# A change to a kernel

A Trainium2 kernel in raw Bass. Each change is traced through the code before it is run; then its result is given, and at the end why.

## The inputs

From the reference program:

~~~python
D_MODEL = 1024
BATCH = 1
SEQ = 1024
DEPTH = 2
GRID_W = 64
CTX_LEN = 256
HEAD_DIM = 64
BLOCK = 128
EPS = 1e-6
ROPE_BASE = 10000.0
DIFF_HEADS = 4
DIFF_V = 2 * HEAD_DIM
SWA_Q_HEADS = 8
SWA_KV_HEADS = 2
SWA_GROUP = SWA_Q_HEADS // SWA_KV_HEADS
WINDOW = 128
MLA_HEADS = 8
MLA_Q_LORA = 512
MLA_KV_LORA = 256
MLA_NOPE = 64
MLA_ROPE = 32
MLA_QK = MLA_NOPE + MLA_ROPE
MLA_V = 64
NA_HEADS = 8
NA_ROWS_MAX = 8
NA_COLS = 16
D_FF = 4 * D_MODEL
N_EVEN = (DEPTH + 1) // 2
N_ODD = DEPTH // 2
EVEN_SPLITS = (DIFF_HEADS * 2 * HEAD_DIM, DIFF_HEADS * 2 * HEAD_DIM, DIFF_HEADS * DIFF_V,
               SWA_Q_HEADS * HEAD_DIM, SWA_KV_HEADS * HEAD_DIM, SWA_KV_HEADS * HEAD_DIM)
ODD_SPLITS = (MLA_Q_LORA, MLA_KV_LORA, MLA_ROPE,
              NA_HEADS * HEAD_DIM, NA_HEADS * HEAD_DIM, NA_HEADS * HEAD_DIM)
EVEN_IN = sum(EVEN_SPLITS)
ODD_IN = sum(ODD_SPLITS)
MIX_OUT = DIFF_HEADS * DIFF_V + SWA_Q_HEADS * HEAD_DIM
kernel_name = 'hybrid_diffusion_prefix_trunk'
~~~

The reference program's inputs, by name, type and shape:

~~~text
x: float32 [1, 1024, 1024]
c: float32 [1, 1024]
ctx: float32 [1, 256, 1024]
c_ctx: float32 [1024]
ada_w: float32 [2, 1024, 6144]
ada_b: float32 [2, 6144]
norm1_g: float32 [2, 1024]
norm2_g: float32 [2, 1024]
w_out: float32 [2, 1024, 1024]
mlp_w1: float32 [2, 1024, 4096]
mlp_w2: float32 [2, 4096, 1024]
ev_w_in: float32 [1, 1024, 2304]
diff_q_g: float32 [1, 64]
diff_k_g: float32 [1, 64]
diff_lam: float32 [1, 4, 64]
diff_subln_g: float32 [1, 128]
swa_q_g: float32 [1, 64]
swa_k_g: float32 [1, 64]
swa_sink: float32 [1, 8]
od_w_in: float32 [1, 1024, 2336]
mla_qa_g: float32 [1, 512]
mla_kva_g: float32 [1, 256]
mla_wq_up: float32 [1, 512, 768]
mla_wkv_up: float32 [1, 256, 1024]
mla_q_g: float32 [1, 96]
mla_k_g: float32 [1, 96]
na_q_g: float32 [1, 64]
na_k_g: float32 [1, 64]
na_rpb: float32 [1, 8, 15, 31]
~~~

## The kernel

This version passes the check below. Parts that the changes do not touch are left out, as marked.

~~~python
from collections import namedtuple
from contextlib import ExitStack, contextmanager
import math
import numpy as np
import concourse.bass as bass
from concourse import mybir
ALU = mybir.AluOpType
ACT = mybir.ActivationFunctionType
AX = mybir.AxisListType
F32 = mybir.dt.float32
F32R = mybir.dt.float32r
P = 128
D_MODEL = 1024
KT = D_MODEL // P
SEQ = 1024
CTX = 256
TOK = SEQ + CTX
NT = TOK // P
LT = SEQ // P
GRID_W = 64
HD = 64
# ... lines 22 to 28 left out
SBUF_END = 229344
VECTORS = 6
RAW_SLOTS = 6
SLICE = 4
MLA_HEADS, MLA_QK, MLA_NOPE, MLA_ROPE, MLA_V = 8, 96, 64, 32, 64
MLA_QL, MLA_KVL = 512, 256
NA_HEADS, NA_COLS, NA_ROWS = 8, 16, 8
RPB_R, RPB_C = 2 * NA_ROWS - 1, 2 * NA_COLS - 1
PADW = 2 * GRID_W - 1
def f32(ap):
    return ap.bitcast(F32)
class Phases:
    def __init__(self, nc):
        self.nc, self.before, self.kept = nc, None, []
    @contextmanager
    def phase(self, name, sems):
        st = ExitStack()
# ... lines 46 to 49 left out
        self.before = (st, s)
# ... lines 51 to 54 left out
    def end(self):
        with self.nc.Block() as block:
            @block.sync
            def _(sp):
                self.clear_before(sp)
                for sem in self.kept:
                    sp.sem_clear(sem)
        self.before[0].close()
class Ahead:
    def __init__(self, k, st, name, end):
        self.k, self.name, self.end = k, name, end
        self.near, self.far, self.bias, self.tab = [st.enter_context(k.nc.semaphore(f"{name}_{n}")) for n in ("near", "far", "bias", "tab")]
        k.phases.kept += [self.near, self.far, self.bias, self.tab]
    def tile(self, name, shape, dt=F32):
        self.end -= 4 * math.prod(shape[1:])
        assert self.end % 32 == 0
        return self.k.nc.alloc_sbuf_tensor_at(f"{self.name}_{name}", shape, dt, offset=self.end)
class RowsAhead:
    def __init__(self, k, st, name, layer, first):
        n_tok = TOK if layer == 0 else SEQ
        self.k, self.layer, self.first = k, layer, first
        self.offset = next_free(k.nc) + 8 * n_tok * (KT + FFC // P) + 3 * 8 * KT * P
        self.rows = k.nc.alloc_sbuf_tensor_at(f"{name}_rows", [P, 4, KT // 2 * P], F32, offset=self.offset)
        self.loaded = st.enter_context(k.nc.semaphore(f"{name}_loaded"))
# ... lines 79 to 82 left out
class HeadAhead(Ahead):
    def __init__(self, k, st, name, end, loader, table, sink=None, bias=None):
        super().__init__(k, st, name, end)
        self.loader, self.bias_loader, self.table, self.sink = loader, bias, table, sink
        self.mtab = self.tile("mtab", [P, 6, P])
        self.sinks = self.tile("sinks", [P, NA_HEADS]) if sink is not None else None
        self.q, self.k_ = self.tile("q", [2 * HD, 1, TOK], F32R), self.tile("k", [2 * HD, 1, TOK], F32R)
# ... lines 90 to 95 stand in the diff
        flat = self.table.rearrange("p m c -> p (m c)") if len(self.table.shape) == 3 else self.table
        sp.dma_start(self.mtab[:].rearrange("p m c -> p (m c)")[:, 0:flat.shape[1]], flat).then_inc(self.tab, 16)
        self.loader(sp, 0, 0, (self.q[:], self.k_[:], None, self.q_ext[0:HD], self.k_ext[0:HD]), self.near, self.far)
        if self.bias_loader is not None:
            self.bias_loader(sp, 0, 0, self.raw[:], self.rawT[:], self.bias)
class DiffAhead(Ahead):
    def __init__(self, k, st, name, end):
# ... lines 103 to 108 stand in the diff
        for part in range(2):
            for half in range(2):
                sp.dma_start(f32(self.k0[half * HD:(half + 1) * HD, part]), k.qkA[8, part * HD:(part + 1) * HD]).then_inc(self.near, 16)
        sp.dma_start(f32(self.q[1][:]), k.qkA[1]).then_inc(self.far, 16)
        sp.dma_start(self.v[:], k.vA.rearrange("(t p) d -> p t d", p=P)[:, :, 0:2 * HD]).then_inc(self.far, 16)
class ProjectionStart:
    def __init__(self, k, st, name, layer, w_in, col0, raw_at, h_at):
        nc = k.nc
        self.raw_at, self.h_at, self.slots = raw_at, h_at, RAW_SLOTS
        self.raw = nc.alloc_sbuf_tensor_at(f"{name}_wraw", [P, RAW_SLOTS, 512], F32, offset=raw_at)
# ... lines 119 to 121 left out
        self.weights, self.tile = [st.enter_context(nc.semaphore(f"{name}_{n}")) for n in ("weights", "tile")]
        k.phases.kept += [self.weights, self.tile]
    def load_weights(self, sp):
        for x in range(RAW_SLOTS):
            sp.dma_start(self.raw[:, x], self.w[x]).then_inc(self.weights, 16)
# ... lines 127 to 136 left out
        self.raw = [[q_raw[:, f, 0] for f in range(KT - 1)] + [rest[:, KT * w:KT * w + MLA_QL]],
                    [rest[:, f * w:(f + 1) * w] for f in range(KT)]]
# ... lines 139 to 152 left out
def next_free(nc):
    return -(-nc.sbuf_base // 32) * 32
def token_chunks(n):
    return [(c, min(512, n - c)) for c in range(0, n, 512)]
def shape_constants():
    out = {}
    def rope(rot):
# ... lines 160 to 163 left out
        ar, ac = row[:, None] * freqs, col[:, None] * freqs
# ... lines 165 to 175 left out
    before, after = np.where(c >= q, 0, MASKED), np.where(c <= q, 0, MASKED)
# ... lines 177 to 180 left out
    first, last = np.zeros((2, P, P), np.float32)
# ... lines 182 to 186 left out
class Core:
    def __init__(self, nc, st, ins, out):
        self.nc, self.ins, self.out = nc, ins, out
        self.phases = Phases(nc)
        def sb(name, shape, dt=F32):
            return st.enter_context(nc.sbuf_tensor(name, shape, dt))
# ... lines 193 to 204 left out
        self.qkA = dram("qkA", [16, P, TOK])
# ... lines 206 to 213 left out
        self.mix = [dram(f"mix{i}", [TOK, D_MODEL]) for i in range(2)]
        self.bias = dram("rpb_bias", [GRID_W, NA_HEADS * RPB_R, GRID_W])
        self.biasT = dram("rpb_biasT", [GRID_W, RPB_R + 1, NA_HEADS, GRID_W])
class ProjectionAhead:
    def __init__(self, k, name, n_cols, units, prepared):
# ... lines 219 to 221 left out
        def tile(nm, shape, dt=F32):
            t = nc.alloc_sbuf_tensor_at(f"{name}_{nm}", shape, dt, offset=self.end)
            self.end += 4 * math.prod(shape[1:])
            assert self.end % 32 == 0
            return t
        self.wh, self.wl = tile("wh", [P, KT, n_cols], F32R), tile("wl", [P, KT, n_cols], F32R)
        self.raw_at = self.end
        self.raw, self.h = tile("wraw", [P, RAW_SLOTS, 512]), tile("hfull", [P, KT, P])
# ... lines 230 to 235 left out
        first, last = units[0], units[-1]
# ... lines 237 to 239 left out
    def hold(self, nc, st, name):
        assert next_free(nc) == self.base
        st.enter_context(nc.sbuf_tensor(f"{name}_held", [P, (self.end - nc.sbuf_base) // 4], F32))
# ... lines 243 to 254 left out
def opening(k, w_in, col0, made):
# ... lines 256 to 259 left out
    with k.phases.phase("open", names) as s, ExitStack() as st:
        made.hold(nc, st, "open")
        def sb(name, shape, dt=F32):
            return st.enter_context(nc.sbuf_tensor(name, shape, dt))
        HALF = D_MODEL // 2
        HF, GF = HALF // P, KT // 2
        XB, RAW = 4, RAW_SLOTS
# ... lines 267 to 280 left out
        TB, BB, CB, AB = 0, 4, 5, 6
# ... lines 282 to 294 left out
        with nc.Block() as block:
# ... lines 296 to 484 left out
            def _(dve):
# ... lines 486 to 504 left out
                def vector_part(f):
# ... lines 506 to 509 left out
                    raw = group(on_dve, f // GF)[:, f % GF]
                    for w in range(2):
                        if f == 0:
                            part = nc.vector.tensor_scalar(a_acc[:, w], raw, sil2[:, f, w:w + 1], None, ALU.mult)
                        else:
                            part = nc.vector.scalar_tensor_tensor(out=a_acc[:, w], in0=raw, scalar=sil2[:, f, w:w + 1],
                                                                  in1=a_acc[:, w], op0=ALU.mult, op1=ALU.add)
                        part.then_inc(s.aacc, 1)
                def modulation(n, nth):
# ... lines 519 to 523 left out
                    part = k.ps[:, BB if n == on_dve else CB, 0:2 * HF].rearrange("p (f a) -> p f a", a=2)
# ... lines 525 to 606 left out
def project(k, name, layer, w_in, col0, n_cols, units, keeps_h, sums_at=None, vectors=(), ahead_of=None, made=None,
# ... lines 608 to 624 left out
    RAW, LAG, TB, GC = RAW_SLOTS, 2, 4, 512
# ... lines 626 to 628 left out
    v_width = max(u.v for u in units)
# ... lines 630 to 645 left out
    with k.phases.phase(name, names) as s, ExitStack() as st:
        def sb(nm, shape, dt=F32):
            return st.enter_context(nc.sbuf_tensor(f"{name}_{nm}", shape, dt))
        if made is not None:
            made.hold(nc, st, name)
            assert keeps_h and ropes and made.n_cols == n_cols
            wh, wl, raw, h, hb = made.wh, made.wl, made.raw, made.h, made.hb
            if begins is not None:
                assert (begins.raw_at, begins.h_at) == (made.raw_at, made.h_at)
        elif begun is not None:
            assert ropes and not keeps_h
            wh, wl, raw, hb = sb("wh", [P, KT, n_cols], F32R), sb("wl", [P, KT, n_cols], F32R), begun.raw, begun.hb
# ... lines 658 to 664 left out
        else:
            wh, wl = sb("wh", [P, KT, n_cols], F32R), sb("wl", [P, KT, n_cols], F32R)
            assert begins is None or next_free(nc) == begins.raw_at
            raw = sb("wraw", [P, RAW, 512])
# ... lines 669 to 696 left out
        def stores_landed(sp):
            for p in range(2):
                sp.wait_ge(qd[p], 16 * ((len(head_jobs) + 1 - p) // 2))
                if value_jobs:
                    sp.wait_ge(vd[p], 16 * ((len(value_jobs) + 1 - p) // 2))
                if keeps_h:
                    sp.wait_ge(hs[p], 16 * NT // 2)
        def h_tile(t):
            return f32(hb[:, t % 2].rearrange("p a f q -> p (a f q)"))
        with nc.Block() as block:
# ... lines 707 to 915 left out
            def _(dve):
# ... lines 917 to 965 left out
                def vector_part(a):
# ... lines 967 to 972 left out
                    for w in range(2):
                        here = a_acc[g % ACCS][:, w]
                        if f == 0:
                            part = nc.vector.tensor_scalar(here, raw[:, x % RAW], k.sil2[:, f, w:w + 1], None, ALU.mult)
                        else:
                            part = nc.vector.scalar_tensor_tensor(out=here, in0=raw[:, x % RAW], scalar=k.sil2[:, f, w:w + 1],
                                                                  in1=here, op0=ALU.mult, op1=ALU.add)
                        part.then_inc(s.aacc, 1)
                def vector_sum(g):
                    HF = GC // P
# ... lines 983 to 1057 left out
def project_low_rank(k, name, layer, w_in, q, kv, begun, stores_before):
    nc = k.nc
    H, D, R = MLA_HEADS, MLA_QK, MLA_ROPE
# ... lines 1061 to 1068 left out
    RT = [x.rank // P for x in ranks]
# ... lines 1070 to 1076 left out
    with k.phases.phase(name, names) as s, ExitStack() as st:
        def sb(nm, shape, dt=F32):
            return st.enter_context(nc.sbuf_tensor(f"{name}_{nm}", shape, dt))
# ... lines 1080 to 1091 left out
        raw, hb = begun.raw, begun.hb
# ... lines 1093 to 1120 left out
        with nc.Block() as block:
# ... lines 1122 to 1228 left out
            def _(act):
# ... lines 1230 to 1258 left out
                def stage_low(n):
# ... lines 1260 to 1262 left out
                    rt = RT[jobs[n][1]]
# ... lines 1264 to 1417 left out
class BiasSpread:
# ... lines 1419 to 1428 left out
    def in_slices(self, copy):
        for c in range(0, GRID_W, SLICE):
            last = copy(slice(c, c + SLICE))
# ... lines 1432 to 1456 left out
class Piece:
    def __init__(self, q, runs, masks=(), bias=None):
        self.q, self.masks, self.bias = q, masks, bias
        self.tiles, self.mm, col = [], [], 0
        for key, n in runs:
            for c in range(0, n, P):
                self.tiles.append(((key + c) // P, min(P, n - c)))
            while n:
                m = min(n, 512 - col % 512)
                if self.mm and self.mm[-1][0] + self.mm[-1][2] == col and self.mm[-1][1] + self.mm[-1][2] == key and col % 512:
                    self.mm[-1] = (self.mm[-1][0], self.mm[-1][1], self.mm[-1][2] + m)
                else:
                    self.mm.append((col, key, m))
                col, key, n = col + m, key + m, n - m
        self.width = col
def window_pieces():
    out = []
    for q in range(LT):
        lo, hi = max(0, q - 1), min(LT, q + 2)
        masks = ([(0, CTX)] if q > 0 else []) + ([(1, CTX + (q + 1 - lo) * P)] if q < LT - 1 else [])
        out.append(Piece(q, [(SEQ, CTX), (lo * P, (hi - lo) * P)], masks=masks))
    return out + [Piece(q, [(SEQ, CTX)]) for q in range(LT, NT)]
def neighbour_pieces():
    out = []
    for q in range(LT):
        rows = [min(max(r - NA_ROWS // 2, 0), 2 * LT - NA_ROWS) for r in (2 * q, 2 * q + 1)]
        n = rows[1] - rows[0] + NA_ROWS
        n += n % 2
        out.append(Piece(q, [(SEQ, CTX), (rows[0] * GRID_W, n * GRID_W)],
                         bias=(rows[0] - 2 * q + NA_ROWS - 1, n, rows[1] > rows[0])))
    return out
# ... lines 1488 to 1495 left out
        self.block, self.key, self.q, self.n, self.first, self.last = block, key, q, n, first, last
def steps_of_head(pieces):
    seen = [[t for t, _ in u.tiles] for u in pieces]
    out, blocks = [], []
    for b, q0 in enumerate(range(0, len(pieces), 4)):
        tiles = range(q0, min(q0 + 4, len(pieces)))
        blocks.append((q0, len(tiles)))
        for key in [LT] + list(range(LT)) + list(range(LT + 1, NT)):
            qs = [q for q in tiles if key in seen[q]]
            if qs:
                assert qs == list(range(qs[0], qs[-1] + 1))
# ... lines 1507 to 1513 stand in the diff
    BANK = 512
    head_steps, head_blocks = steps_of_head(pieces)
    NS, NB = len(head_steps), len(head_blocks)
    V, NU, BLOCKS = 2 * NS, 2 * NQ, 2 * NB
    three = parts == "three"
    PT, LAG = 4, 3 if split else 2
    assert V % PT == 0
# ... lines 1521 to 1528 left out
    for u in 2 * list(reversed(range(NU))):
        b = (u // NQ) * NB + u % NQ // 4
        following = place[u + 1] if u + 1 < NU else place[0] + V
# ... lines 1532 to 1547 left out
    with k.phases.phase(name, names) as s, ExitStack() as st:
        def sb(nm, shape, dt=F32):
            return st.enter_context(nc.sbuf_tensor(f"{name}_{nm}", shape, dt))
        D = MLA_QK if three else HD
        if three:
            q_sb, k_sb = [[sb(f"{a}{p}", [D + 1, 2, TOK], F32R) for p in range(2)] for a in "qk"]
            q_top, k_top = [[a[:, 0] for a in slots] for slots in (q_sb, k_sb)]
        else:
            q_sb, k_sb = [[sb(f"{a}{p}", [2 * D, 1, TOK], F32R) if p or ahead is None else None for p in range(2)] for a in "qk"]
# ... lines 1557 to 1560 left out
        v_sb = sb("v", [P, 2, NT, v_width + 1])
        pt_sb = sb("pt", [P, PT, BANK])
        if split:
            vh, vl = sb("vh", [P, 2, NT, v_width + 1], F32R), sb("vl", [P, 2, NT, v_width + 1], F32R)
            ph, pl = sb("ph", [P, PT, BANK], F32R), sb("pl", [P, PT, BANK], F32R)
        diag = sb("diag", [P, BLOCKS, 4, P], F32R)
# ... lines 1567 to 1573 stand in the diff
            sinks = ahead.sinks
        if bias is not None:
# ... lines 1576 to 1592 stand in the diff
            elif isinstance(i, int) and i == 0:
                eng.wait_ge(ahead.near, 16 * near)
            else:
                eng.wait_ge(s.ld0, i * 16 * near)
        def far_loaded(eng, i, p):
            if p or ahead is None:
                eng.wait_ge(s.lf0 if p == 0 else s.lf1, i * 16 * far + 16 * far)
            elif isinstance(i, int) and i == 0:
                eng.wait_ge(ahead.far, 16 * (far - 1))
# ... lines 1602 to 1604 left out
        def bias_loaded(eng, i, p):
            if p:
                eng.wait_ge(s.bl1, i * 6 * 16 + 6 * 16)
            elif isinstance(i, int) and i == 0:
                eng.wait_ge(ahead.bias, 6 * 16)
# ... lines 1610 to 1621 left out
        def rough_added(p, u):
            out = [(c, P, wmask[:, m]) for m, c in u.masks]
            if u.bias:
                e0, n, edge = u.bias
                flat = b_sb[:, p].rearrange("p e c -> p (e c)")
                c, end = CTX, CTX + n * GRID_W
# ... lines 1628 to 1648 left out
        with nc.Block() as block:
            @block.sync
            def _(sp):
                def fetch(i, p, free):
                    if bias is not None:
                        if free:
                            wait_then_store(sp, s.bp, (i - 1) * 2 + p + 1, s.mk)
                        bias(sp, i, p, raw[p][:], rawT[p][:], s.bl0 if p == 0 else s.bl1)
                    if free:
                        wait_then_store(sp, s.pv, (i - 1) * V + (p + 1) * NS, s.mk)
                    load_head(sp, i, p, (q_sb[p][:], k_sb[p][:], v_sb[:, p, :, 0:v_width], q_top[p][0:D], k_top[p][0:D]),
                              s.ld0 if p == 0 else s.ld1, s.lf0 if p == 0 else s.lf1)
                def pair(i, first, last):
                    if first:
# ... lines 1663 to 1669 left out
                        fetch(0, 1, False)
                        if beside is not None:
                            beside.loads(s, sp)
                    if last and ahead_of is not None:
                        ahead_of.load(sp)
                    if last and rows_of is not None:
                        rows_of.load(sp)
# ... lines 1677 to 1692 stand in the diff
                    pe.wait_ge(s.rt, 1 if sink is None else 2)
                def rough(i, u, free):
                    p, piece = u // NQ, pieces[u % NQ]
                    if u % NQ == 0:
                        near_loaded(pe, i, p)
                        if bias is not None:
                            pe.wait_ge(s.bb, i * 2 + p + 1)
# ... lines 1700 to 1709 left out
                def extreme(i, b, free):
                    p, (q0, n) = b // NB, head_blocks[b % NB]
                    pe.wait_ge(s.dg, unit_nth(i, p * NQ + q0 + n - 1))
# ... lines 1713 to 1716 left out
                def score(i, x, first):
                    p, t = x // NS, head_steps[x % NS]
                    b = p * NB + t.block
                    keys, qs = slice(t.key * P, (t.key + 1) * P), slice(t.q * P, (t.q + t.n) * P)
# ... lines 1721 to 1723 left out
                    if x % NS == 0:
                        far_loaded(pe, i, p)
                        if bias is not None:
                            pe.wait_ge(s.bp, i * 2 + p + 1)
# ... lines 1728 to 1790 left out
            def _(act):
# ... lines 1792 to 1816 left out
                def take_sums(i, b, first):
                    act.wait_ge(s.pv, nth(i, last_step[b]))
# ... lines 1819 to 1821 left out
                    nc.scalar.copy(oT_sb[:, b % 2, 0:n], k.ps[0:v_width + 1, OB, 0:n]).then_inc(s.ocp, 1)
# ... lines 1823 to 1838 left out
                for b in after(LAG):
                    take_sums(PAIRS - 1, b, False)
            @block.vector
            def _(dve):
                nc.vector.memset(v_sb[:, :, :, v_width:], 1.0).then_inc(s.vone, 1)
                if tables:
                    dve.wait_ge(ahead.tab, 16 * tables)
                if sink is not None:
# ... lines 1847 to 1853 stand in the diff
                        if free:
                            dve.wait_ge(s.S, nth(i - 1, (p + 1) * NS - 1))
                        nc.vector.tensor_tensor(b_sb[:, p], raw[p][:], cmask.unsqueeze(1).broadcast_to([P, BR, GRID_W]), ALU.add).then_inc(s.bb, 1)
                    elif y == 1:
                        nc.vector.tensor_tensor(rawT[p][:], rawT[p][:], cmaskT.unsqueeze(1).broadcast_to([P, ND, P]),
                                                ALU.add).then_inc(s.bh, 1)
                    elif y == 2:
                        dve.wait_ge(s.bh, i * 4 + 2 * p + 1)
                        nc.vector.tensor_copy(bT[:, p, 0], rawT[p][:]).then_inc(s.bh, 1)
                    else:
                        dve.wait_ge(s.bh, i * 4 + 2 * p + 2)
                        nc.vector.tensor_tensor(bT[:, p, 1], rawT[p][:], f32(bT[:, p, 0]), ALU.subtract).then_inc(s.bp, 1)
                def maximum(i, u, first):
# ... lines 1867 to 1883 left out
                    if sink is not None and j == n - 1:
                        if not first:
                            dve.wait_ge(s.es, block_nth(i - 1, b))
                        nc.vector.tensor_scalar(sinkm[:, b, 0:n], f32(negmax[:, b, 0:n]), sinks[:, bass.ds(i * 2 + p, 1)], None,
                                                ALU.add).then_inc(s.sm, 1)
                def result(i, b, first):
# ... lines 1890 to 1894 left out
                    if sink is not None:
                        dve.wait_ge(s.es, me)
                        nc.vector.tensor_tensor(rowsum[:, 0:n], total, esink[:, b, 0:n], ALU.add).then_inc(s.ls, 1)
# ... lines 1898 to 1901 left out
                    if not first and b % NB == 0:
                        dve.wait_ge(s.st0 if p == 0 else s.st1, i * 16)
                    nc.vector.tensor_tensor(o_sb[:, p, q0:q0 + n], turned[:, :, 0:v_width],
                                            rowsum[:, 0:n].unsqueeze(2).broadcast_to([P, n, v_width]), ALU.mult).then_inc(s.o, 1)
                def values_low(i, p):
                    dve.wait_ge(s.vh, i * 2 + p + 1)
                    nc.vector.tensor_tensor(vl[:, p], v_sb[:, p], f32(vh[:, p]), ALU.subtract).then_inc(s.vl, 1)
                def low_part(i, x):
                    x = x % V
                    n = head_steps[x % NS].n * P
                    dve.wait_ge(s.ex, nth(i, x))
                    nc.vector.tensor_tensor(pl[:, x % PT, 0:n], pt_sb[:, x % PT, 0:n], f32(ph[:, x % PT, 0:n]), ALU.subtract).then_inc(s.lo, 1)
                def pair(i, first, last):
                    for x in range(V):
                        if first and x == 0:
                            for y in range(4 if bias is not None else 0):
                                head_bias(0, 0, y, False)
                            for u in range(NU):
                                if place[u] < 0:
                                    maximum(0, u, True)
                        if split and not (first and x == 0):
                            low_part(i - 1 if x == 0 else i, x - 1)
                        if split and x % NS == 1:
                            values_low(i, x // NS)
                        for n, p, y in biases_at(x) if bias is not None else ():
                            if not (last and n):
                                head_bias(i + n, p, y, n or not first)
# ... lines 1929 to 1935 left out
                if split:
                    low_part(PAIRS - 1, V - 1)
                for b in after(LAG + 1):
                    result(PAIRS - 1, b, False)
            @block.gpsimd
            def _(pool):
                for p in range(2):
                    nc.gpsimd.tensor_copy(k_top[p][D:D + 1], k.ones[D:D + 1, 0:1].broadcast_to([1, TOK])).then_inc(s.kone, 1)
# ... lines 1944 to 1949 stand in the diff
            return 3, 3
        q_sb, k_sb, v_sb, q_top, k_top = places
        h, kh, vh = i * 2 + p, k_index(i, p), v_index(i, p)
        if q_sb is not None:
            keys(sp, h, kh, q_sb, k_sb, q_top, k_top, near, far)
        if v_sb is not None:
            sp.dma_start(v_sb, v_dram.rearrange("(t p) d -> p t d", p=P)[:, :, bass.ds(vh * v_width, v_width)]).then_inc(far, 16)
    def keys(sp, h, kh, q_sb, k_sb, q_top, k_top, near, far):
        one = lambda x: qk[bass.ds(x, 1)].squeeze(0)
        sp.dma_start(f32(q_sb[:, 0, 0:n_q]), one(h + q_base)[:, 0:n_q]).then_inc(near, 16)
        for half in range(2):
            sp.dma_start(f32(k_sb[half * HD:(half + 1) * HD, 0]), one(kh)[0:HD]).then_inc(near, 16)
# ... lines 1962 to 1964 left out
def parts_loader(k):
    def load(sp, i, p, places, near, far):
        if sp is None:
            return 2, 3
        q_sb, k_sb, v_sb, _, _ = places
        h = i * 2 + p
        one = lambda x: k.qkC[bass.ds(x, 1)].squeeze(0)
        for part, sem in enumerate((near, far)):
            sp.dma_start(f32(q_sb[0:MLA_QK, part, 0:SEQ]), one(h)[part, :, 0:SEQ]).then_inc(sem, 16)
            sp.dma_start(f32(k_sb[0:MLA_QK, part]), one(h + MLA_HEADS)[part]).then_inc(sem, 16)
        sp.dma_start(v_sb, k.vC.rearrange("(t p) d -> p t d", p=P)[:, :, bass.ds(h * MLA_V, MLA_V)]).then_inc(far, 16)
    return load
def bias_loader(k):
    def load(sp, i, p, place, placeT, sem):
        first_row = (i * 2 + p) * RPB_R + 1
        for q in range(2):
            sp.dma_start(place[q * GRID_W:(q + 1) * GRID_W],
                         k.bias[:, bass.ds(first_row - q, 2 * NA_ROWS - 2)]).then_inc(sem, 16)
            for key in range(2):
                first = 1 + q - key
                rows = k.biasT[:, first:first + 2 * NA_ROWS - 2].rearrange("k (d two) h c -> k d two h c", two=2)[:, :, 0]
# ... lines 1986 to 1992 stand in the diff
    names = "ld0 ld1 lm0 lm1 lf0 lf1 lam lp lr le l1 nl S mx ex r1 c mix T ev pv r0 o st0 st1"
    with k.phases.phase(name, names) as s, ExitStack() as st:
# ... lines 1995 to 2011 stand in the diff
            return i * V + v + 1
        def map_nth(i, v, m):
            return (i * V + v) * 2 + m + 1
        def turns(v):
            return -(-len(pieces[v % NQ].tiles) // 4)
        def turn_nth(i, v, c):
            return i * sum(turns(x) for x in range(V)) + sum(turns(x) for x in range(v)) + c + 1
        N = PAIRS * V
        def unit(n):
            return n // V, n % V
        def exp_place(i, v):
            return (i * V + v) % 3
        with nc.Block() as block:
            @block.sync
            def _(sp):
# ... lines 2027 to 2047 stand in the diff
                    for p in range(2):
                        sp.wait_ge(s.o, i * V + (p + 1) * NQ)
                        if i + 1 < PAIRS:
                            fetch(i + 1, p)
                        elif p == 0:
# ... lines 2053 to 2060 stand in the diff
                    if p == 0 and i == 0 and m == 0:
# ... lines 2062 to 2070 stand in the diff
                    if p == 0 and i == 0:
                        pe.wait_ge(ahead.far, 16 * 2)
                    elif p == 0:
                        pe.wait_ge(s.lf0, i * 16 * 3)
                    else:
                        pe.wait_ge(s.lf1, (i + 1) * 16 * 3)
# ... lines 2077 to 2090 left out
                def turn(i, v, c):
                    if c == 0:
                        pe.wait_ge(s.mix, nth(i, v))
# ... lines 2094 to 2161 left out
            def _(dve):
# ... lines 2163 to 2176 left out
                def mixed(i, v):
# ... lines 2178 to 2184 left out
                    nc.vector.scalar_tensor_tensor(out=e_sb[:, e, 0, 0:w], in0=e_sb[:, e, 1, 0:w], scalar=coef[:, b:b + 1],
                                                   in1=e_sb[:, e, 0, 0:w], op0=ALU.mult, op1=ALU.add).then_inc(s.mix, 1)
                def result(i, v):
# ... lines 2188 to 2190 left out
                    dve.wait_ge(s.pv, nth(i, v))
                    if i and v % NQ == 0:
                        dve.wait_ge(s.st0 if p == 0 else s.st1, i * 16)
# ... lines 2194 to 2199 left out
                for n in range(N):
                    if n + 1 < N:
                        maxima(*unit(n + 1), 1)
                    if n:
                        result(*unit(n - 1))
                    if n + 2 < N:
                        maxima(*unit(n + 2), 0)
# ... lines 2207 to 2212 stand in the diff
            x = k.xT[:, bass.ds(n, 1), a:b].squeeze(1)
            ps = k.ps[:, bank:bank + (n_tok + 511) // 512].rearrange("p b c -> p (b c)")[:, a:b]
# ... lines 2215 to 2221 stand in the diff
    SB = len(chunks)
    C, F, U = FF // FFC, FFC // P, FFC // P + KT
    NP, NU = len(parts), len(parts) * KT
    assert NU % 2 == 0
    tiles_of = [range(c0 // P, (c0 + w) // P) for c0, w in parts]
# ... lines 2227 to 2249 left out
    with k.phases.phase(name, names) as s, ExitStack() as st:
        def sb(nm, shape, dt=F32):
            return st.enter_context(nc.sbuf_tensor(f"{name}_{nm}", shape, dt))
# ... lines 2253 to 2258 left out
        raw = sb("raw", [P, 2, KT, P])
# ... lines 2260 to 2296 left out
        with nc.Block() as block:
            @block.sync
            def _(sp):
                def fetch_rows(t):
                    if t >= RB:
                        sp.wait_ge(s.T, t - RB + 1)
                    c = slice(halves(t)[0] * P, (halves(t)[-1] + 1) * P)
                    sp.dma_start(rows[:, t % RB, c], k.mix[layer][t * P:(t + 1) * P, c]).then_inc(rows_in[t % RB], 16)
                def fetch_out(u):
# ... lines 2306 to 2319 stand in the diff
                for u in range(2, NU):
                    fetch_out(u)
                    t = turned_beside(u - 2)
                    if t is not None and t + RB < nt:
                        fetch_rows(t + RB)
                def chunk(c, first, last):
                    for e in range(U):
# ... lines 2327 to 2331 left out
                        sp.dma_start(raw[:, e % 2, 0:places(e)[2]], src).then_inc(s.wr0 if e % 2 == 0 else s.wr1, 16)
# ... lines 2333 to 2610 left out
            def _(dve):
# ... lines 2612 to 2750 left out
                def modulation_part(c, f, first):
# ... lines 2752 to 2758 left out
                    for w in range(2):
                        if f == 0:
                            part = nc.vector.tensor_scalar(a_acc[:, w], a_raw, k.sil2[:, f, w:w + 1], None, ALU.mult)
                        else:
                            part = nc.vector.scalar_tensor_tensor(out=a_acc[:, w], in0=a_raw, scalar=k.sil2[:, f, w:w + 1],
# ... lines 2764 to 2780 left out
                if following is not None:
                    next_accumulate(KT - 2)
                    dve.wait_ge(s.modd, 1)
                    for j, c0 in ((1, 16), (4, 32)):
                        m = k.mods[:, layer + 1, j]
                        c0 += (layer + 1) * KT
                        nc.vector.scalar_tensor_tensor(out=m, in0=m, scalar=1.0, in1=k.cols[:, c0:c0 + KT].unsqueeze(2).broadcast_to([P, KT, 2]),
                                                       op0=ALU.add, op1=ALU.mult).then_inc(s.scaled, 1)
            @block.gpsimd
            def _(pool):
                if following is not None:
# ... lines 2792 to 2794 left out
                    for q in range(1, PQ):
                        nc.gpsimd.tensor_tensor(mid, k.ident[:, 0:Q] if q == 1 else mid, k.ident[:, q * Q:(q + 1) * Q], ALU.add).then_inc(s.sel, 1)
# ... lines 2797 to 2804 left out
def trunk(nc, out, **ins):
    with ExitStack() as st:
# ... lines 2807 to 2810 left out
        ahead_b = HeadAhead(k, st, "hb", SBUF_END, load_b, ins["wtab"], sink=ins["swa_sink"][0])
        ahead_a = DiffAhead(k, st, "ha", ahead_b.end)
        rows_0, rows_1 = RowsAhead(k, st, "h0", 0, KT // 2), RowsAhead(k, st, "h1", 1, 0)
        ahead_d = HeadAhead(k, st, "hd", SBUF_END, load_d, ins["ntab"], bias=bias_loader(k))
        units_b = [Unit(512, 512, 8, ins["swa_q_g"][0], HD ** -0.5, True, k.qkB, 0),
                   Unit(1024, 256, 2, ins["swa_k_g"][0], 1.0, True, k.qkB, 8, v=128, v_dst=k.vB),
                   Unit(0, 512, v=512, v_dst=k.vA)]
        made_b = ProjectionAhead(k, "pb", 1280, units_b, 2)
        opening(k, ev, 1024, made_b)
        start_a = ProjectionStart(k, st, "pa", 0, ev, 0, made_b.raw_at, made_b.h_at)
        stores_b = project(k, "pb", 0, ev, 1024, 1280, units_b, keeps_h=True, vectors=(2, 3), made=made_b, begins=start_a)
        stores_a = project(k, "pa", 0, ev, 0, 1024, [
# ... lines 2823 to 2834 stand in the diff
        start_c = LowRankStart(k, st, "pc", 1, od, next_free(k.nc), weights_end, weights_end + 8 * RAW_SLOTS * 256 + 4 * KT * P)
        stores_d = project(k, "pd", 1, od, MLA_QL + MLA_KVL + MLA_ROPE, 1536, [
            Unit(0, 512, 8, ins["na_q_g"][0], HD ** -0.5, False, k.qkD, 0, latents=True),
            Unit(512, 512, 8, ins["na_k_g"][0], 1.0, False, k.qkD, 8),
            Unit(1024, 512, v=512, v_dst=k.vD)], keeps_h=True, sums_at=NEXT_BANK, begins=start_c)
        project_low_rank(k, "pc", 1, od,
# ... lines 2841 to 2851 stand in the diff
    import numpy as _np
    import concourse.bacc as _bacc
    from concourse import mybir as _mybir
    from concourse.bass_utils import run_bass_kernel_spmd as _run
    nc = _bacc.Bacc("TRN2", target_bir_lowering=False, num_devices=1)
# ... lines 2857 to 2865 left out
~~~

## The check

Each version is built for the chip and then run in the instruction-level simulator with its race detector on. The run must end, and the outputs must be finite and agree with the reference within bounds. A version can fail by a data race, a semaphore race, a deadlock, NaN or inf, wrong values, a read of memory that it has not written, or a refusal by the build. The simulator fills memory that was never written with NaN and refuses most reads of bytes that still belong to an earlier tile.

## Change 1, to the kernel above

~~~diff
--- before.py
+++ after.py
@@ -90,6 +90,27 @@
         self.q_ext, self.k_ext = self.tile("qe", [HD + 1, TOK], F32R), self.tile("ke", [HD + 1, TOK], F32R)
         if bias is not None:
             self.raw, self.rawT = self.tile("br", [P, 2 * NA_ROWS - 2, GRID_W]), self.tile("brT", [P, NA_ROWS - 1, P])
+        self.first, self.built = self.end, None
+    def hold_biases(self, st, end):
+        self.end = end
+        self.rmask = self.tile("rm", [P, 4, P], F32R)
+        self.b = self.tile("b", [P, 2, 2 * NA_ROWS - 2, GRID_W], F32R)
+        self.bT = self.tile("bT", [P, 2, 2, NA_ROWS - 1, P], F32R)
+        self.built = st.enter_context(self.k.nc.semaphore(f"{self.name}_built"))
+        self.k.phases.kept.append(self.built)
+    def build(self, pool):
+        nc, mtab = self.k.nc, self.mtab
+        pool.wait_ge(self.tab, 16)
+        nc.gpsimd.tensor_copy(self.rmask[:], mtab[:, 0:4]).then_inc(self.built, 1)
+        pool.wait_ge(self.bias, 6 * 16)
+        nc.gpsimd.tensor_tensor(self.b[:, 0], self.raw[:], mtab[:, 5, 0:GRID_W].unsqueeze(1).broadcast_to([P, 2 * NA_ROWS - 2, GRID_W]),
+                                ALU.add).then_inc(self.built, 1)
+        nc.gpsimd.tensor_tensor(self.rawT[:], self.rawT[:], mtab[:, 4].unsqueeze(1).broadcast_to([P, NA_ROWS - 1, P]),
+                                ALU.add).then_inc(self.built, 1)
+        pool.wait_ge(self.built, 3)
+        nc.gpsimd.tensor_copy(self.bT[:, 0, 0], self.rawT[:]).then_inc(self.built, 1)
+        pool.wait_ge(self.built, 4)
+        nc.gpsimd.tensor_tensor(self.bT[:, 0, 1], self.rawT[:], f32(self.bT[:, 0, 0]), ALU.subtract).then_inc(self.built, 1)
     def load(self, sp):
         if self.sink is not None:
             sp.dma_start(self.sinks[:], self.sink.unsqueeze(0).broadcast_to([P, NA_HEADS])).then_inc(self.tab, 16)
@@ -103,6 +124,13 @@
         super().__init__(k, st, name, end)
         self.q = [self.tile(f"q{m}", [P, TOK], F32R) for m in range(2)]
         self.k0, self.v = self.tile("k0", [P, 2, TOK], F32R), self.tile("v", [P, NT, 2 * HD])
+        self.k1 = k.nc.alloc_sbuf_tensor_at(f"{name}_k1", [P, 2, TOK], F32R, offset=end)
+        self.keys = st.enter_context(k.nc.semaphore(f"{name}_keys"))
+        k.phases.kept.append(self.keys)
+    def load_keys(self, sp):
+        for part in range(2):
+            for half in range(2):
+                sp.dma_start(f32(self.k1[half * HD:(half + 1) * HD, part]), self.k.qkA[9, part * HD:(part + 1) * HD]).then_inc(self.keys, 16)
     def load(self, sp):
         k = self.k
         sp.dma_start(f32(self.q[0][:]), k.qkA[0]).then_inc(self.near, 16)
@@ -1507,7 +1535,7 @@
                 out.append(Step(b, key, qs[0], len(qs), key == LT, key == NT - 1))
     return out, blocks
 def attend(k, name, pieces, heads, load_head, parts, split, v_width, mix, mix_col, sink=None, bias=None, beside=None, ahead=None, ahead_of=None, rows_of=None,
-           stores_before=None):
+           stores_before=None, o_at=None, keys_of=None, builds=None):
     nc = k.nc
     NQ = len(pieces)
     PAIRS = heads // 2
@@ -1567,7 +1595,6 @@
         negmax = sb("nm", [P, BLOCKS, 4], F32R if sink is not None else F32)
         oT_sb = sb("oT", [v_width + 1, 2, BANK])
         top, rowsum = sb("top", [P, 2]), sb("ls", [P, 4])
-        o_sb = sb("o", [P, 2, NQ, v_width])
         if sink is not None:
             sinkm, esink = sb("sinkm", [P, BLOCKS, 4]), sb("es", [P, BLOCKS, 4])
             wmask, wband = sb("wm", [P, 2, P], F32R), sb("wb", [P, 3, P], F32R)
@@ -1576,17 +1603,25 @@
             BR, ND = 2 * NA_ROWS - 2, NA_ROWS - 1
             raw = [ahead.raw, sb("br", [P, BR, GRID_W])]
             rawT = [ahead.rawT, sb("brT", [P, ND, P])]
-            b_sb, bT = sb("b", [P, 2, BR, GRID_W], F32R), sb("bT", [P, 2, 2, ND, P], F32R)
-            rmask = sb("rm", [P, 4, P], F32R)
+            b_sb, bT, rmask = ahead.b, ahead.bT, ahead.rmask
         mtab = ahead.mtab if sink is not None or bias is not None else None
         tables = 2 if sink is not None else 1 if bias is not None else 0
         if bias is not None:
             cmaskT, cmask = mtab[:, 4], mtab[:, 5, 0:GRID_W]
         if beside is not None:
             beside.tiles(sb)
+        if o_at is not None:
+            assert next_free(nc) <= o_at
+            sb("gap", [P, (o_at - next_free(nc)) // 4])
+        o_sb = sb("o", [P, 2, NQ, v_width])
+        def stores_landed(sp):
+            if beside is not None:
+                sp.wait_ge(s.bias, 32)
+            sp.wait_ge(s.st0, 16 * PAIRS)
+            sp.wait_ge(s.st1, 16 * PAIRS)
         for other in (ahead, ahead_of):
             assert other is None or nc.sbuf_base <= other.end
-        assert rows_of is None or nc.sbuf_base <= rows_of.offset and rows_of.offset + 8192 <= ahead.end
+        assert rows_of is None or nc.sbuf_base <= rows_of.offset and rows_of.offset + 8192 <= ahead.first
         def near_loaded(eng, i, p):
             if p or ahead is None:
                 eng.wait_ge(s.ld0 if p == 0 else s.ld1, i * 16 * near + 16 * near)
@@ -1677,16 +1712,15 @@
                     for p in range(2):
                         if not last:
                             fetch(i + 1, p, True)
+                        if last and p == 0 and keys_of is not None:
+                            sp.wait_ge(s.pv, i * V + NS)
+                            keys_of.load_keys(sp)
                         wait_then_store(sp, s.o, i * BLOCKS + (p + 1) * NB, s.mk)
                         dst = mix.rearrange("(t p) d -> p t d", p=P)[:, 0:NQ, bass.ds((i * 2 + p) * v_width + mix_col, v_width)]
                         sp.dma_start(dst, o_sb[:, p]).then_inc(s.st0 if p == 0 else s.st1, 16)
                     if first and beside is not None:
                         beside.last_store(s, sp)
                 walk(sp, PAIRS, pair)
-                if beside is not None:
-                    sp.wait_ge(s.bias, 32)
-                sp.wait_ge(s.st0, 16 * PAIRS)
-                sp.wait_ge(s.st1, 16 * PAIRS)
             @block.tensor
             def _(pe):
                 if tables:
@@ -1847,7 +1881,11 @@
                     nc.vector.tensor_copy(wmask[:], mtab[:, 0:2]).then_inc(s.rt, 1)
                     nc.vector.tensor_copy(wband[:], mtab[:, 2:5]).then_inc(s.rt, 1)
                 if bias is not None:
-                    nc.vector.tensor_copy(rmask[:], mtab[:, 0:4]).then_inc(s.rt, 1)
+                    dve.wait_ge(ahead.built, 5)
+                    dve.sem_inc(s.rt, 1)
+                    dve.sem_inc(s.bb, 1)
+                    dve.sem_inc(s.bh, 2)
+                    dve.sem_inc(s.bp, 1)
                 def head_bias(i, p, y, free):
                     if y == 0:
                         bias_loaded(dve, i, p)
@@ -1944,6 +1982,9 @@
                     pool.wait_ge(s.kone, p + 1)
                 if beside is not None:
                     beside.on_gpsimd(s, pool)
+                if builds is not None:
+                    builds.build(pool)
+    return stores_landed
 def stacked_loader(qk, q_base, k_index, v_dram, v_index, v_width, n_q):
     def load(sp, i, p, places, near, far):
         if sp is None:
@@ -1986,7 +2027,7 @@
                 sp.dma_start(placeT[key * GRID_W:(key + 1) * GRID_W, :, q * GRID_W:(q + 1) * GRID_W],
                              rows[:, :, bass.ds(i * 2 + p, 1)].squeeze(2)).then_inc(sem, 16)
     return load
-def attend_diff(k, name, ins, ahead, rows_of):
+def attend_diff(k, name, ins, ahead, rows_of, stores_before, o_at):
     nc = k.nc
     pieces = [Piece(q, [(0, TOK)]) for q in range(LT)] + [Piece(q, [(SEQ, CTX)]) for q in range(LT, NT)]
     NQ, V, PAIRS, DV = NT, 2 * NT, DIFF_HEADS // 2, 2 * HD
@@ -1995,17 +2036,20 @@
         def sb(nm, shape, dt=F32):
             return st.enter_context(nc.sbuf_tensor(f"{name}_{nm}", shape, dt))
         q_sb = [ahead.q, [sb(f"q1{m}", [P, TOK], F32R) for m in range(2)]]
-        k_sb = [[ahead.k0, sb("k01", [P, 2, TOK], F32R)], [sb(f"k1{m}", [P, 2, TOK], F32R) for m in range(2)]]
+        k_sb = [[ahead.k0, ahead.k1], [sb(f"k1{m}", [P, 2, TOK], F32R) for m in range(2)]]
         v_sb = [ahead.v, sb("v1", [P, NT, DV])]
         e_sb = sb("e", [P, 3, 2, TOK])
         pt_sb = sb("pt", [P, 2, NT, P])
         negmax = sb("nm", [P, 2, 2])
         rowsum = sb("ls", [P, 4, 2])
         r1, coef, r0 = sb("r1", [P, 2]), sb("c", [P, 2]), sb("r0", [P, 2])
-        o_sb = sb("o", [P, 2, NQ, DV])
+        o_sb = nc.alloc_sbuf_tensor_at(f"{name}_o", [P, 2, NQ, DV], F32, offset=o_at)
         lam4, lprod, lsum, nlam = sb("lam4", [P, 4, HD]), sb("lprod", [P, 2, HD]), sb("lsum", [P, 2]), sb("nlam", [P, 1])
         TB, OB = 6, 7
-        assert nc.sbuf_base <= ahead.end and SBUF_END - 23 * 1024 <= rows_of.offset
+        def stores_landed(sp):
+            sp.wait_ge(s.st0, 16 * PAIRS)
+            sp.wait_ge(s.st1, 16 * PAIRS)
+        assert nc.sbuf_base <= o_at and o_at + 8 * NQ * DV <= ahead.end and SBUF_END - 23 * 1024 <= rows_of.offset
         def scores(b):
             return k.ps[:, 3 * b:3 * b + 3].rearrange("p b c -> p (b c)")
         def nth(i, v):
@@ -2027,21 +2071,18 @@
                 def fetch(i, p):
                     hd = i * 2 + p
                     far = s.lf0 if p == 0 else s.lf1
-                    for m in range(1 if hd == 0 else 0, 2):
+                    for m in range(2):
                         sem = (s.ld0, s.ld1)[p] if m == 0 else (s.lm0, s.lm1)[p]
-                        if hd:
-                            sp.dma_start(f32(q_sb[p][m][:, 0:512]), k.qkA[hd * 2 + m, :, 0:512]).then_inc(sem, 16)
+                        sp.dma_start(f32(q_sb[p][m][:, 0:512]), k.qkA[hd * 2 + m, :, 0:512]).then_inc(sem, 16)
                         for part in range(2):
                             for half in range(2):
                                 sp.dma_start(f32(k_sb[p][m][half * HD:(half + 1) * HD, part]),
                                              k.qkA[8 + hd * 2 + m, part * HD:(part + 1) * HD]).then_inc(sem, 16)
-                    if hd == 0:
-                        return
                     sp.dma_start(v_sb[p][:], k.vA.rearrange("(t p) d -> p t d", p=P)[:, :, hd * DV:(hd + 1) * DV]).then_inc(far, 16)
                     for m in range(2):
                         sp.dma_start(f32(q_sb[p][m][:, 512:]), k.qkA[hd * 2 + m, :, 512:]).then_inc(far, 16)
-                fetch(0, 0)
                 sp.dma_start(lam4[:], ins["diff_lam"][0].unsqueeze(0).broadcast_to([P, 4, HD])).then_inc(s.lam, 16)
+                stores_before(sp)
                 k.phases.clear_before(sp)
                 fetch(0, 1)
                 for i in range(PAIRS):
@@ -2053,8 +2094,6 @@
                             rows_of.load(sp)
                         dst = k.mix[0].rearrange("(t p) d -> p t d", p=P)[:, :, (i * 2 + p) * DV:(i * 2 + p + 1) * DV]
                         sp.dma_start(dst, o_sb[:, p]).then_inc(s.st0 if p == 0 else s.st1, 16)
-                sp.wait_ge(s.st0, 16 * PAIRS)
-                sp.wait_ge(s.st1, 16 * PAIRS)
             @block.tensor
             def _(pe):
                 def keys_loaded(i, p, m):
@@ -2062,9 +2101,9 @@
                         pe.wait_ge(ahead.near, 16 * 5)
                     elif p == 0 and i == 0:
                         pe.wait_ge(ahead.far, 16 * 2)
-                        pe.wait_ge(s.lm0, 16 * 4)
+                        pe.wait_ge(ahead.keys, 16 * 4)
                     elif p == 0:
-                        pe.wait_ge(s.ld0 if m == 0 else s.lm0, i * 16 * 5 + 16 * 4 * m)
+                        pe.wait_ge(s.ld0 if m == 0 else s.lm0, i * 16 * 5)
                     else:
                         pe.wait_ge(s.ld1 if m == 0 else s.lm1, (i + 1) * 16 * 5)
                 def rest_loaded(i, p):
@@ -2207,6 +2246,7 @@
                     if n + 1 < N:
                         mixed(*unit(n + 1))
                 result(*unit(N - 1))
+    return stores_landed
 def add_gated(k, dve, layer, gate, n, bank, n_tok):
     for w, a, b in ((0, 0, SEQ), (1, SEQ, n_tok)):
         if b > a:
@@ -2215,7 +2255,7 @@
             ins = k.nc.vector.scalar_tensor_tensor(out=x, in0=ps, scalar=k.mods[:, layer, gate, bass.ds(n, 1), w], in1=x,
                                                    op0=ALU.mult, op1=ALU.add)
     return ins
-def layer_end(k, name, layer, n_tok, parts, w_out, w1, w2, ahead, subln=None, following=None):
+def layer_end(k, name, layer, n_tok, parts, w_out, w1, w2, ahead, stores_before, subln=None, following=None):
     nc = k.nc
     nt = n_tok // P
     chunks = token_chunks(n_tok)
@@ -2306,14 +2346,13 @@
                     if u >= 2:
                         sp.wait_ge(s.wlo, u - 1)
                     sp.dma_start(raw[:, u % 2], w_dram[u % KT]).then_inc(s.wr0 if u % 2 == 0 else s.wr1, 16)
-                fetch_rows(0)
                 fetch_out(0)
-                fetch_rows(1)
+                fetch_out(1)
                 if subln is not None:
                     sp.dma_start(gain[:], subln.unsqueeze(1)).then_inc(s.g, 16)
-                fetch_out(1)
-                fetch_rows(2)
-                fetch_rows(3)
+                stores_before(sp)
+                for t in range(4):
+                    fetch_rows(t)
                 k.phases.clear_before(sp)
                 for t in range(4, min(nt, RB + 4)):
                     fetch_rows(t)
@@ -2823,12 +2862,14 @@
             Unit(0, 512, 8, ins["diff_q_g"][0], HD ** -0.5, True, k.qkA, 0),
             Unit(512, 512, 8, ins["diff_k_g"][0], 1.0, True, k.qkA, 8)], keeps_h=False, ahead_of=ahead_b, vectors=(4, 5),
             begun=start_a, stores_before=stores_b)
-        attend(k, "ab", window_pieces(), 8,
+        ahead_d.hold_biases(st, rows_1.offset)
+        stores_ab = attend(k, "ab", window_pieces(), 8,
                load_b,
                "two", False, HD, k.mix[0], 512, sink=ins["swa_sink"][0], beside=BiasSpread(k, ins["na_rpb"][0]),
-               ahead=ahead_b, ahead_of=ahead_a, stores_before=stores_a)
-        attend_diff(k, "aa", ins, ahead_a, rows_0)
-        layer_end(k, "e0", 0, TOK, [(0, 512), (512, 512), (1024, 256)], ins["w_out"][0], ins["mlp_w1"][0], ins["mlp_w2"][0], rows_0,
+               ahead=ahead_b, ahead_of=ahead_a, stores_before=stores_a, keys_of=ahead_a)
+        o_at = next_free(k.nc) + 100 * 1024
+        stores_aa = attend_diff(k, "aa", ins, ahead_a, rows_0, stores_ab, o_at)
+        layer_end(k, "e0", 0, TOK, [(0, 512), (512, 512), (1024, 256)], ins["w_out"][0], ins["mlp_w1"][0], ins["mlp_w2"][0], rows_0, stores_aa,
                   subln=ins["diff_subln_g"][0], following=ins["ada_w"][1])
         od = ins["od_w_in"][0]
         weights_end = next_free(k.nc) + 8 * KT * 1536
@@ -2841,11 +2882,13 @@
             Rank(0, MLA_QL, 0, ins["mla_qa_g"][0], ins["mla_wq_up"][0], ins["mla_q_g"][0], MLA_QK ** -0.5, 0, False),
             Rank(MLA_QL, MLA_KVL, MLA_ROPE, ins["mla_kva_g"][0], ins["mla_wkv_up"][0], ins["mla_k_g"][0], 1.0,
                  MLA_HEADS, True), start_c, stores_d)
-        attend(k, "ac", [Piece(q, [(0, TOK)]) for q in range(LT)], MLA_HEADS, parts_loader(k), "three", True, MLA_V, k.mix[1], 0, ahead_of=ahead_d)
-        attend(k, "ad", neighbour_pieces(), NA_HEADS,
+        stores_ac = attend(k, "ac", [Piece(q, [(0, TOK)]) for q in range(LT)], MLA_HEADS, parts_loader(k), "three", True, MLA_V, k.mix[1], 0,
+                           ahead_of=ahead_d, builds=ahead_d)
+        stores_ad = attend(k, "ad", neighbour_pieces(), NA_HEADS,
                load_d,
-               "two", True, HD, k.mix[1], 512, bias=bias_loader(k), ahead=ahead_d, rows_of=rows_1)
-        layer_end(k, "e1", 1, SEQ, [(0, 512), (512, 512)], ins["w_out"][1], ins["mlp_w1"][1], ins["mlp_w2"][1], rows_1)
+               "two", True, HD, k.mix[1], 512, bias=bias_loader(k), ahead=ahead_d, rows_of=rows_1, stores_before=stores_ac,
+               o_at=next_free(k.nc) + 84 * 1024)
+        layer_end(k, "e1", 1, SEQ, [(0, 512), (512, 512)], ins["w_out"][1], ins["mlp_w1"][1], ins["mlp_w2"][1], rows_1, stores_ad)
         k.phases.end()
 _OUTS = [((1, SEQ, D_MODEL), "float32")]
 def kernel(**inputs):
~~~

### Trace

1. Hunks in order.
- `HeadAhead`: new `first`, `hold_biases` (tiles `rmask`, `b`, `bT` placed downward from a given end, semaphore `built`), `build` (five Pool instructions).
- `DiffAhead`: `k1` placed at `offset=end`, semaphore `keys`, `load_keys` (four DMAs).
- `attend`: new arguments; `o_sb` allocated last, after an optional gap; `b_sb, bT, rmask` come from `ahead`; the final store waits move into `stores_landed`.
- `attend` sync: `load_keys` on the last pair, after `s.pv`.
- `attend` vector: the `rmask` copy is replaced by a wait on `built` and `sem_inc` of `rt, bb, bh, bp`.
- `attend` gpsimd: `builds.build(pool)`.
- `attend_diff`: uses `ahead.k1`, `o_sb` at `o_at`, drops `fetch(0, 0)`, changes the `lm0` waits, defers the store waits.
- `layer_end`: `fetch_rows` moves after `stores_before`.
- `trunk`: wiring.

2. Semaphores `bb, bh, bp` in phase "ad". The new prologue on the vector engine:
`dve.wait_ge(ahead.built, 5)`, then `rt` +1, `bb` +1, `bh` +2, `bp` +1.
This stands in for head (0,0). Is the old work for head (0,0) removed? The vector `pair` is untouched by the diff:
`if first and x == 0: for y in range(4 if bias is not None else 0): head_bias(0, 0, y, False)`.
In "ad" `bias` is set, so all four parts still run. `head_bias` increments `bb` once (y=0), `bh` twice (y=1, 2), `bp` once (y=3). After head (0,0) the counts are bb=2, bh=4, bp=2, while every waiter keeps its old constant, which assumes bb=1, bh=2, bp=1.

3. Head (0,0) by hand.
- y=0: `bias_loaded` waits `ahead.bias >= 96`, met. It writes `b_sb[:, 0]` from `raw[0]` and `cmask`. TensorE's `rough` waits `pe.wait_ge(s.bb, i * 2 + p + 1)` = 1, met by the prologue's `sem_inc`. `rough_added` builds `flat` from `b_sb[:, p]`, and the matmuls that read it are left out. The prologue's increments release TensorE before this second write of `b_sb[:, 0]` has finished, so write and read are unordered.
- y=1: `tensor_tensor(rawT[p], rawT[p], cmaskT, add)` in place, bh goes 2→3. `rawT[0]` is `ahead.rawT`, which `build` already masked, so the mask goes in twice.
- y=2: `dve.wait_ge(s.bh, i * 4 + 2 * p + 1)` = 1. The count is already 2 from `sem_inc(s.bh, 2)`, so the wait is met without y=1's increment. `tensor_copy(bT[:, 0, 0], rawT[0])` reads what y=1 writes. The Trainium skill, page "VectorE: DVE Perf Modes", states that a read-after-write between consecutive Vector instructions is not safe without a semaphore. This pair is back to back on every schedule.
- y=3: waits `bh >= 2`, met the same way; it reads `bT[:, 0, 0]` just written by y=2 with nothing ordering them. TensorE's `score` waits `bp >= 1`, met by the prologue.

4. Later heads. Head (0,1): TensorE waits `bb >= 2` and `bp >= 2`, both reached by the repeated head (0,0). The vector waits `bh >= 3, 4` are also met early. For the last head (i=3, p=1) the wait is `bb >= 8`, reached after head (3,0). The offset of one head lasts to the end. Counts only exceed the constants, so nothing hangs here.

Which report fits? Each increment of `bb, bh, bp` comes from the vector engine in program order, so a given wait value is met by one definite increment, only the wrong one. The visible fault is a pair of unordered memory accesses.

5. `build` on Pool in phase "ac". `tab >= 16`: `ahead_d` has no sink, so `load` issues one table DMA. `bias >= 96`: `bias_loader` issues 2 × (1 + 2) = 6 DMAs. Both are issued on the last pair through `ahead_of.load(sp)`. `built >= 3` precedes the copy of `rawT`, and `built >= 4` precedes the subtract. All operands are SBUF. Pool already writes an F32R tile (`k_top`) by `tensor_copy`; a Pool `tensor_tensor` into F32R is new, and the Trainium skill does not say whether it is refused. The `wait_ge(self.built, 3)` counts all three earlier increments, so it is unambiguous.

6. Placement of `hold_biases`. Sizes: `rmask` 4·512 = 2048, `b` 4·2·14·64 = 7168, `bT` 4·2·2·7·128 = 14336; total 23552 bytes below `rows_1.offset`. With layer 1, the offset is `next_free + 8·1024·(8 + FFC//P) + 24576`; `FFC` is left out. `ahead_d.end` drops to that address, and `assert nc.sbuf_base <= other.end` now binds "ac" and "ad". Whether "ac" meets it cannot be told from the printed lines. The same holds for `assert next_free(nc) <= o_at` at +84 KiB in "ad", where `o` takes 4·2·8·64 = 4096 bytes above it.

7. `k1` over `ahead_b`. `end` is `ahead_b.end`, and `k1` takes 4·2·1280 = 10240 bytes upward. The lowest tiles there are `k_ext` (5120) and `q_ext` (5120), exactly 10240. They serve slot p=0 in "ab". `load_keys` follows `sp.wait_ge(s.pv, i * V + NS)`, the constant `fetch` uses to free slot 0 of pair i (`(i - 1) * V + (p + 1) * NS` called with i+1). On the last pair slot 0 is not refilled. `attend_diff` reads `k1` after `keys >= 64`, four DMAs. The assert `SBUF_END - 23 * 1024 <= rows_of.offset` guards `rows_0`: `ahead_b` holds 3072 + 32 + 4·5120 = 23584 bytes, so `k1` spans 205760 to 216000. `rows_0.load` comes on the last pair after `s.o` for p=0; its lines are left out, but slot 0 keys are finished by then.

8. `lm0` in `attend_diff`. PAIRS = 2. With `fetch(0, 0)` gone, `lm0` gets only `fetch(1, 0)`: 1 + 4 DMAs = 80. The wait `i * 16 * 5` = 80 at i=1 agrees. `ld0` is likewise 80, and `lf0` 48 against `i * 16 * 3`.

9. Deferred store waits. `attend_diff` and `layer_end` call `stores_before(sp)` before `clear_before`, and `layer_end` reads `k.mix` only after it. The use of `stores_before` inside `attend` is left out. One remaining exposure is the old `o_sb` being read by a store while the next phase writes those bytes. In "ab" `o_sb` is now the last tile, and whether vector or scalar tiles of "aa" overlap it cannot be computed. In "aa", `o` is 10240 bytes at +100 KiB; its printed tiles add to 10240 + 20480 + 5120 + 30720 + 10240 = 76800 plus small ones, below 102400. The layout of `layer_end` is left out.

10. Weighing. The fault of steps 2 and 3 is certain on every schedule once "ad" starts: the repeated `head_bias(0, 0, y)` runs with waits already met, so y=2 reads `rawT[0]` unordered with y=1's write, and TensorE reads `b_sb[:, 0]` unordered with y=0. Earlier possibilities (build asserts in step 6, store overlaps in step 9) rest on omitted lines and are not shown. Wrong values come later than head (0,0). A semaphore-race report on the early-met waits is the nearest alternative. The forecast is a data race at the start of phase "ad".

Verdict before the run: it fails with a data race (chance of passing: 4 in 100).

### Result

The version failed with a data race.

~~~text
RaceCondition: Single-core race (core 0)
WRITE(hd_b_4439) without proper synchronization with prior op READ(hd_b_4439) which is PE instruction #12077, but this WRITE is only synchronized with PE instructions through #12074.
Prior Instruction I-22287 :  PE Matmult out=[dt.float32@ps_set+256:[[4096, 128], [1, 256]]] in=[dt.float32r@hd_b_4439_set+384:[[1792, 128], [1, 256]], dt.float32r@identr_sb_set:[[128, 128], [1, 128]]] start_tensor_calc=False stop_tensor_calc=True tile_size=(128, 128) tile_position=(0, 0) 
Current Instruction I-24387 : DVE TensorTensor wait:S[hd_bias]>=96 out=[dt.float32r@hd_b_4439_set:[[1792, 128], [1, 896]]] in=[dt.float32@hd_br_67_set:[[896, 128], [1, 896]], dt.float32@hd_mtab_62_set+640:[[768, 128], [0, 14], [1, 64]]] op=AluOpType.add  update:S[ad_bb]++1
~~~

## Trying a fix

Steps 2 and 3 found this fault. I-24387 is y=0 of the repeated `head_bias(0, 0, y, False)`, with its `hd_bias` >= 96 wait and `ad_bb` increment; I-22287, PE #12077, is an `hd_b` read released by the prologue's increments. DVE covers PE only through #12074.

~~~diff
--- before.py
+++ after.py
@@ -1953,6 +1953,4 @@
                     for x in range(V):
                         if first and x == 0:
-                            for y in range(4 if bias is not None else 0):
-                                head_bias(0, 0, y, False)
                             for u in range(NU):
                                 if place[u] < 0:
~~~

Head (0,0) is now built once, by Pool, and the prologue alone leaves `bb` = 1, `bh` = 2, `bp` = 1, which are the counts every later wait assumes. The refill of `raw[0]` waits on `bp`, which follows `built` >= 5. The patch adds no bytes. The remaining risk is a hidden fault later in "ad" or in "e1", where `o_at` and the deferred store waits meet a layout not printed. Chance of passing: 84 in 100.

The patched version passed the check.

The run confirms that deleting the two-line loop suffices under the check; the patched version was not run on a chip. It cures the fault: the repeated write is gone, and the counts again match the waiters' constants. It gives up no overlap and no part of the change. The `i == 0` branch of `bias_loaded` is likely dead now, which is harmless. The deferred store waits passed only as part of the whole version; no run tested them alone.

## Why change 1 failed

The rule comes from the code: a count may not reach its waiter's constant before every write that the waiter relies on that count for is done. The prologue's `sem_inc` calls follow `build`'s writes through `built` >= 5, so they were sound for those writes; they were not ordered after the repeated y=0 write. Before the change only the y=0 write's own `then_inc` brought `s.bb` to 1, so the read in `rough` followed it.

A chip could be harmed. This write likely repeats the values `build` left, but the Trainium skill, page "Trainium Architecture — The Big Picture", calls unsynchronised access to one memory a real hazard (not run).

The trace in hindsight. Steps 2 and 3 decided it: the y=0 item is the reported pair. The y=1/y=2 pair on `rawT[0]`, listed first in step 10, was not reported. It, the double mask and step 4's one-head offset come from the deleted loop, so the patched version has none of them (their failure: not run).

Step 6's numbers hold on a recount: 2048 + 7168 + 14336 = 23552, and `o` takes 4·2·8·64 = 4096. Its "drops to that address" is loose: `ahead_d.end` stops 23552 bytes below `rows_1.offset`. Step 7 claims too much for its assert: `SBUF_END - 23 * 1024` is 205792, inside the span of `k1` (205760 to 216000), so the assert does not keep `rows_0` off `k1`; only the timing given next does.

The build accepted Pool `tensor_tensor` into F32R and step 6's asserts. Steps 3, 6, 7 and 9 rested on left-out lines; the pass clears step 9's overlaps in the simulator only.

To carry over. When work moves to an earlier phase and bare `sem_inc` calls stand in for its increments, check that the old call site, often in lines the diff does not touch, is gone, and recount each semaphore against its waiters' constants.
